# A change to a kernel

A Trainium2 kernel in raw Bass. Each change is traced through the code before it is run; then its result is given, and at the end why.

## The inputs

From the reference program:

~~~python
D_MODEL = 1024
BATCH = 1
SEQ = 128
DEPTH = 1
DEC_BATCH = 1
DEC_SEQ = 512
PAST_LEN = 128
GRID_W = 64
N_HEADS = 8
QK_DIM = 64
V_DIM = 2 * QK_DIM
QK_COLS = N_HEADS * 2 * QK_DIM
V_COLS = N_HEADS * V_DIM
AXIS_DIM = QK_DIM // 2
ROPE_BASE = 10000.0
CONV_W = D_MODEL
CONV_K = 3
N_GROUPS = 4
EXPERTS_PER_GROUP = 4
N_EXPERTS = N_GROUPS * EXPERTS_PER_GROUP
TOP_K = 2
D_EXPERT = 512
Q_BLOCK = 128
IN_COLS = 3 * CONV_W + 2 * QK_COLS + V_COLS + 2 * D_MODEL
EPS = 1e-6
kernel_name = "hybrid_diffusion_conv_diffattn_hmoe_step"
_drawn_inputs = setup_inputs
def setup_inputs(seed: int = 0) -> dict:
    key = jax.random.key(seed)
    ks = jax.random.split(key, 32)
    f32 = jnp.float32
    def nrm(k, shape, scale=1.0):
        return jax.random.normal(k, shape, f32) * scale
    d = D_MODEL
    return {
        "x_prompt": nrm(ks[0], (BATCH, SEQ, d)),
        "x_sample": nrm(ks[1], (DEC_BATCH, DEC_SEQ, d)),
        "cache_k": nrm(ks[2], (DEC_BATCH, DEPTH, PAST_LEN, N_HEADS, 2, QK_DIM)),
        "cache_v": nrm(ks[3], (DEC_BATCH, DEPTH, PAST_LEN, N_HEADS, V_DIM)),
        "c": nrm(ks[4], (DEC_BATCH, d)),
        "c_ctx": nrm(ks[5], (d,)),
        "w_ada": nrm(ks[6], (DEPTH, d, 6 * d), d ** -0.5),
        "b_ada": nrm(ks[7], (DEPTH, 6 * d), 0.02),
        "norm1_g": 1.0 + nrm(ks[8], (DEPTH, d), 0.02),
        "w_in": nrm(ks[9], (DEPTH, d, IN_COLS), d ** -0.5),
        "conv_w": nrm(ks[10], (DEPTH, CONV_K, CONV_W), CONV_K ** -0.5),
        "w_conv_out": nrm(ks[11], (DEPTH, CONV_W, d), CONV_W ** -0.5),
        "q_norm_g": 1.0 + nrm(ks[12], (DEPTH, QK_DIM), 0.02),
        "k_norm_g": 1.0 + nrm(ks[13], (DEPTH, QK_DIM), 0.02),
        "lambda_q1": nrm(ks[14], (DEPTH, QK_DIM), 0.1),
        "lambda_k1": nrm(ks[15], (DEPTH, QK_DIM), 0.1),
        "lambda_q2": nrm(ks[16], (DEPTH, QK_DIM), 0.1),
        "lambda_k2": nrm(ks[17], (DEPTH, QK_DIM), 0.1),
        "subln_g": 1.0 + nrm(ks[18], (DEPTH, V_DIM), 0.02),
        "w_attn_out": nrm(ks[19], (DEPTH, V_COLS, d), V_COLS ** -0.5),
        "w_o": nrm(ks[20], (DEPTH, d, d), d ** -0.5),
        "norm2_g": 1.0 + nrm(ks[21], (DEPTH, d), 0.02),
        "w_grp": nrm(ks[22], (DEPTH, d, N_GROUPS), d ** -0.5),
        "b_grp": nrm(ks[23], (DEPTH, N_GROUPS), 0.01),
        "w_exp": nrm(ks[24], (DEPTH, d, N_EXPERTS), d ** -0.5),
        "b_exp": nrm(ks[25], (DEPTH, N_EXPERTS), 0.01),
        "w1": nrm(ks[26], (DEPTH, N_EXPERTS, d, D_EXPERT), d ** -0.5),
        "w3": nrm(ks[27], (DEPTH, N_EXPERTS, d, D_EXPERT), d ** -0.5),
        "w2": nrm(ks[28], (DEPTH, N_EXPERTS, D_EXPERT, d), D_EXPERT ** -0.5),
    }
def setup_inputs(seed=0):
    import zlib
    import numpy as np
    out = dict(_drawn_inputs(seed))
    spreads = {}
    factors = {'q_norm_g': 6.288,
     'k_norm_g': 2.826,
     'lambda_q1': 8.0,
     'lambda_q2': 4.457,
     'lambda_k2': 3.253,
     'subln_g': 13.319,
     'b_grp': 15.51,
     'b_exp': 14.283,
     'cache_k': 8.0,
     'cache_v': 8.0,
     'norm2_g': 3.943}
    for name, (base, spread) in spreads.items():
        noise = np.random.default_rng([zlib.crc32(name.encode()), seed]).standard_normal(out[name].shape)
        drawn = base * np.exp(spread * noise) if base else spread * noise
        out[name] = __import__('jax').numpy.asarray(drawn.astype(out[name].dtype))
    for name, factor in factors.items():
        out[name] = (out[name] * factor).astype(out[name].dtype)
    return out
~~~

## The kernel

This version passes the check below. Parts that the changes do not touch are left out, as marked.

~~~python
import math
from contextlib import ExitStack
import numpy as np
import concourse.bass as bass
from concourse import mybir
P = 128
D = 1024
N_LAT = 512
N_CTX = 128
T = N_LAT + N_CTX
NT = T // P
CTX = NT - 1
KT = D // P
HEADS = 8
QK = 64
GROUP_HEADS = 4
GROUPS = HEADS // GROUP_HEADS
GW = GROUP_HEADS * P
KEYS = T
# ... lines 20 to 25 left out
SLOT_BITS = 7
CHUNKS = T // SLOTS
CH = 4096
# ... lines 29 to 34 stand in the diff
BIG = 1e30
COL = {}
for _name, _n in (("b_ada", 48), ("g1", 8), ("g2", 8), ("conv", 24), ("subln", 1), ("cT", 16), ("tokid", NT)):
    COL[_name] = (sum(n for _, n in COL.values()), _n)
COLS = sum(n for _, n in COL.values())
ROW = {}
for _name, _n in (("qg", 64), ("kg", 64), ("lam", 256), ("b_route", 20), ("desc", 4), ("ebase", 16)):
# ... lines 42 to 48 stand in the diff
    for c in range(2):
        names += [("in", 2 + c), ("in", 4 + c), ("in", c)]
    for c in range(2):
# ... lines 52 to 66 stand in the diff
            if z:
                jobs.append(("qkT", 2 * NT * g + z - 1, "act"))
        jobs.append(("v", NT * g, "act"))
# ... lines 70 to 76 stand in the diff
    jobs += [("oT", j, "act") for j in range(2 * NT)]
    for n in range(KT):
        jobs += [("gc", n, "act"), ("cv", n, "dve"), ("ga", n, "act"), ("at", n, "dve")]
    for j in range(2 * NT):
        if j:
            jobs.append(("x2T", j - 1, "act"))
        if j >= 3:
            jobs.append(("route", (j - 3) // 2, "dve") if j % 2 else ("rank", (j - 4) // 2, "dve"))
        jobs.append(("wo", j, "dve"))
        if j >= 2 and j % 2 == 0:
            jobs.append(("logitT", (j - 2) // 2, "act"))
    last = NT - 1
    jobs += [("rank", last - 1, "dve"), ("x2T", 2 * last + 1, "act"), ("logitT", last, "act"), ("route", last, "dve"), ("rank", last, "dve")]
    return jobs + [("count", 0, "dve")]
JOBS = psum_jobs()
INDEX = {(kind, n): j for j, (kind, n, _) in enumerate(JOBS)}
EMPTIED = []
_count = {"dve": 0, "act": 0}
for _, _, _who in JOBS:
    _count[_who] += 1
    EMPTIED.append((_who, _count[_who]))
CHUNK_LIST = weight_chunks()
CHUNK = {name: n for n, name in enumerate(CHUNK_LIST)}
PAIRS = 4
ORDER = [PER_GROUP * (k % EGROUPS) + k // EGROUPS for k in range(EXPERTS)]
XG = 4
# ... lines 103 to 109 stand in the diff
        return INDEX[({"conv": "cv", "attn": "at"}[kind], 4 * n + 3)]
    what, part = divmod(n, 2)
    if what in (3, 4):
        return INDEX[("qk", 2 * NT * part + NT * (what - 3) + NT - 1)]
    if what == 5:
        return INDEX[("v", NT * part + NT - 1)]
    return INDEX[({0: "cb", 1: "cc", 2: "cx", 6: "gc", 7: "ga"}[what], 4 * part + 3)]
def build(nc, io):
    f32, i32, u32 = mybir.dt.float32, mybir.dt.int32, mybir.dt.uint32
    ALU, ACT, AX = mybir.AluOpType, mybir.ActivationFunctionType, mybir.AxisListType.X
    mult, add, sub = ALU.mult, ALU.add, ALU.subtract
    with ExitStack() as ctx:
        def sb(name, cols, dt=f32, rows=P):
            return ctx.enter_context(nc.sbuf_tensor(name, [rows, cols], dt))
        def sem(name):
            return ctx.enter_context(nc.semaphore(name))
        ring = sb("weight_ring", W_SLOTS * CH)
        x_sb = sb("x", NT * D)
        cols = sb("cols", COLS)
        rows = sb("rows", ROWS)
        mod = sb("mod", 96)
        rwts = sb("router_weights", KT * 20)
        ident = sb("ident", P)
        ones = sb("ones", P)
        tri = sb("tri", P)
        silu_c = sb("silu_c", 16)
        a1 = sb("scale1_g", 16)
        rowpack = sb("rowpack", 64)
        stat = sb("stat", 5 * NT)
# ... lines 139 to 161 left out
        Z = 10240
        def at(off, n, rows_=P):
            return arena[0:rows_, off:off + n]
        hT = at(0, KT * T).rearrange("p (k t) -> p k t", k=KT)
        o_tok = at(5120, NT * D).rearrange("p (i n) -> p i n", i=NT)
        qT = at(Z, 2560).rearrange("p (h t) -> p h t", h=GROUP_HEADS)
        kT = at(Z + 2560, 3072).rearrange("p (h t) -> p h t", h=GROUP_HEADS)
        v_sb = at(Z + 5632, 3072).rearrange("p (i n) -> p i n", i=NT + 1)
# ... lines 170 to 176 stand in the diff
        kc = at(Z + 16896, 512)
        ropet = at(Z + 8704, 512)
        xn = at(5120, NT * D).rearrange("p (i n) -> p i n", i=NT)
        rowpackT = at(Z, P, 64)
        oT = at(Z, KT * T).rearrange("p (k t) -> p k t", k=KT)
        uT = at(Z + 5120, KT * T).rearrange("p (k t) -> p k t", k=KT)
        mixT = at(5120, KT * T).rearrange("p (k t) -> p k t", k=KT)
        PADW = T + 4
# ... lines 185 to 193 left out
        h2 = at(Z + 5120, NT * D).rearrange("p (i n) -> p i n", i=NT)
        x2T = at(Z, KT * T).rearrange("p (i k t) -> p i k t", i=NT, k=KT)
# ... lines 196 to 200 left out
        e_less, e_exp = at(Z + 15392, NT), at(Z + 15397, NT)
        sums = at(Z + 15402, 2 * NT)
        logitT = [at(Z + 15424 + P * b, P, 20) for b in range(2)]
# ... lines 204 to 209 stand in the diff
        xgT = at(4096, 1024).rearrange("p (k s) -> p k s", k=KT)
        sg = at(Z, 512)
        hh = at(Z + 512, 512)
# ... lines 213 to 217 left out
        slot = [ring[:, CH * s:CH * (s + 1)] for s in range(W_SLOTS)]
        gu_slot = [slot[2], slot[3], slot[0], slot[1]]
        psum = ctx.enter_context(nc.psum_tensor("psum", [P, 4096], f32))
        pair = [psum[:, 1024 * j:1024 * (j + 1)] for j in range(PAIRS)]
        table_psum = pair[PAIRS - 1][:, 512:512 + EXPERTS * CHUNKS]
        weight_psum = pair[PAIRS - 2][:, 512:512 + EXPERTS * CHUNKS]
        def col(name):
            return cols[:, COL[name][0]:COL[name][0] + COL[name][1]]
        def row(name):
            return rows[:, ROW[name][0]:ROW[name][0] + ROW[name][1]]
        rows_dram, h2_dram = io["rows_scratch"], io["h2_scratch"]
        def chunk_src(name):
            kind, n = name
# ... lines 231 to 239 stand in the diff
        s_vc = [sem(f"cached_v_loaded{g}") for g in range(GROUPS)]
        s_w = [sem(f"weights_loaded{s}") for s in range(W_SLOTS)]
        s_job = sem("psum_job_done")
        s_emptied = {"dve": sem("emptied_by_dve"), "act": sem("emptied_by_act")}
        s_pool, s_dve, s_act = sem("pool_steps"), sem("dve_steps"), sem("act_steps")
# ... lines 245 to 250 stand in the diff
        s_sq, s_ss, s_sd, s_zn, s_m1, s_zr = (sem(n) for n in ("qk_squares", "qk_sums", "qk_sqrt", "qk_normed", "qk_cos_part", "qk_roped"))
        s_nk, s_nv = sem("new_k_stored"), sem("new_v_stored")
# ... lines 253 to 279 left out
        def emptied(eng, j):
            who, count = EMPTIED[j]
            eng.wait_ge(s_emptied[who], count)
        def job_done(eng, kind, n):
            eng.wait_ge(s_job, INDEX[(kind, n)] + 1)
        def job_psum(kind, n):
            return pair[INDEX[(kind, n)] % PAIRS]
        def more_chunks(eng, body):
            eng.wait_ge(s_meta, 1)
            total = eng.value_load(meta[0:1, 32:33], min_val=0, max_val=EXPERTS * CHUNKS)
            with eng.If(total > 0):
                with eng.Fori(0, EXPERTS) as e:
                    count = eng.value_load(meta[0:1, bass.ds(e, 1)], min_val=0, max_val=T)
# ... lines 293 to 297 left out
        def _(sp):
            sp.dma_start(cols[:, :], io["cols"]).then_inc(s_cols, 16)
            sp.dma_start(rows[:, :], io["rows"].to_broadcast([P, ROWS])).then_inc(s_rows, 16)
            def load_chunk(n):
# ... lines 302 to 312 stand in the diff
                load_chunk(n)
            sp.wait_ge(s_rowsT, 1)
            sp.dma_start(rows_dram, rowpackT[:, :]).then_inc(s_rowsout, 16)
            sp.wait_ge(s_rowsout, 16)
            for n in range(24, 30):
                load_chunk(n)
            def mod_row(dst, r):
                return sp.dma_start(dst, rows_dram[8 * r:8 * (r + 1), :].rearrange("a b -> (a b)").unsqueeze(0).to_broadcast([P, D]))
            emptied(sp, INDEX[("cb", KT - 1)])
# ... lines 322 to 329 left out
            def load_gate_up(e, b):
                for j, w in enumerate((io["w1"], io["w3"])):
                    sp.dma_start(gu_slot[2 * b + j].rearrange("p (k n) -> p k n", k=KT), up_src(w, e)).then_inc(s_wgu[b], 16)
            def load_down(e, b):
                sp.dma_start(down[b].rearrange("p (k n) -> p k n", k=4), down_src(e)).then_inc(s_wd[b], 16)
            load_gate_up(ORDER[0], 0)
            for i in range(NT - 1):
                sp.wait_ge(s_x2, 2 * i + 2)
                sp.dma_start(io["y_sample"][P * i:P * (i + 1), :], x_sb[:, D * i:D * (i + 1)]).then_inc(s_outx, 16)
                sp.wait_ge(s_h2, i + 1)
                sp.dma_start(h2_dram[P * i:P * (i + 1), :], h2[:, i, :]).then_inc(s_h2out, 16)
            job_done(sp, "wo", 2 * NT - 1)
            load_gate_up(ORDER[1], 1)
            sp.wait_ge(s_xg[0], 16)
            sp.dma_start(io["y_prompt"], x_sb[:, D * CTX:D * NT]).then_inc(s_outx, 16)
# ... lines 345 to 347 left out
            sp.wait_ge(s_h2out, 16 * NT)
            for v in range(2):
                mod_row(gate2[:, v, :], 6 + v).then_inc(s_g2rows, 16)
            for k in range(1, EXPERTS):
                if k + 1 < EXPERTS:
                    sp.wait_ge(s_gu, k)
                    load_gate_up(ORDER[k + 1], (k + 1) % 2)
                if 2 <= k:
                    sp.wait_ge(s_d, 2 * k - 2)
                    load_down(ORDER[k], k % 2)
            def more(e, c, k):
                sp.wait_ge(s_d, k * 2 + 2 * EXPERTS)
                for j, w in enumerate((io["w1"], io["w3"])):
                    sp.dma_start(gu_slot[j].rearrange("p (k n) -> p k n", k=KT), up_src(w, e)).then_inc(s_ofw, 16)
                sp.dma_start(down[0].rearrange("p (k n) -> p k n", k=4), down_src(e)).then_inc(s_ofw, 16)
            more_chunks(sp, more)
            job = sp.value_load(meta[0:1, 32:33], min_val=0, max_val=EXPERTS * CHUNKS)
            sp.wait_ge(s_outx, 16 * NT)
            for b in range(2):
                sp.wait_ge(s_put[b], 16 * EXPERTS)
            with sp.If(job > 0):
                sp.wait_ge(s_ofst, job)
                sp.sem_inc(s_ofst, 1)
            sp.wait_ge(s_nk, 16 * GROUPS)
            sp.wait_ge(s_nv, 16 * GROUPS)
        @block.gpsimd
        def _(pool):
            steps = [0]
            def link(ins):
                steps[0] += 1
                ins.then_inc(s_pool, 1)
                pool.wait_ge(s_pool, steps[0])
# ... lines 380 to 387 left out
            for z in range(2 * NT * GROUPS):
# ... lines 389 to 391 left out
                if zz == 0:
# ... lines 393 to 395 left out
                    pool.dma_start(kc, io["cache_k"][:, GW * g:GW * (g + 1)]).then_inc(s_kc[g], 16)
                    pool.dma_start(v_sb[:, 4, :], io["cache_v"][:, GW * g:GW * (g + 1)]).then_inc(s_vc[g], 16)
# ... lines 398 to 402 left out
                if i == CTX:
                    g_row = row("qg" if which == 0 else "kg")
                    nc.gpsimd.tensor_tensor(qk_r[b].rearrange("p (s d) -> p s d", d=QK), qk_n[b].rearrange("p (s d) -> p s d", d=QK),
                                            g_row.unsqueeze(1).to_broadcast([P, 8, QK]), mult).then_inc(s_zr, 1)
                    if which == 1:
                        pool.wait_ge(s_zr, z + 1)
                        pool.dma_start(io["new_k"][:, GW * g:GW * (g + 1)], qk_r[b]).then_inc(s_nk, 16)
                    continue
                src = qk_n[b].rearrange("p (s x a f) -> p s x a f", s=8, x=2, a=2)
# ... lines 412 to 416 left out
                nc.gpsimd.tensor_tensor(qk_r[b], qk_r[b], qk_s[b], add).then_inc(s_zr, 1)
            def gather(b, index, signal):
                nc.gpsimd.indirect_dma_start(xg[b], None, h2_dram, bass.IndirectOffsetOnAxis(ap=index, axis=0)).then_inc(signal, 16)
            def take_rows(b, lat, ctx_, signal):
                nc.gpsimd.indirect_dma_start(acc_lat[b], None, io["y_sample"], bass.IndirectOffsetOnAxis(ap=lat, axis=0),
                                             bounds_check=N_LAT - 1, oob_is_err=False).then_inc(signal, 16)
                nc.gpsimd.indirect_dma_start(acc_ctx[b], None, io["y_prompt"], bass.IndirectOffsetOnAxis(ap=ctx_, axis=0),
                                             bounds_check=N_CTX - 1, oob_is_err=False).then_inc(signal, 16)
            def put_lat(b, lat, signal):
                nc.gpsimd.indirect_dma_start(io["y_sample"], bass.IndirectOffsetOnAxis(ap=lat, axis=0), acc_lat[b], None,
                                             bounds_check=N_LAT - 1, oob_is_err=False).then_inc(signal, 16)
# ... lines 428 to 473 left out
        def _(act):
            A = nc.scalar.activation
# ... lines 476 to 505 stand in the diff
                b = z % 2
                job_done(act, "qk", z)
                if z >= 2:
                    act.wait_ge(s_zr, z - 1)
                A(qk_s[b], job_psum("qk", z)[:, 0:512], ACT.Square).then_inc(s_sq, 1)
                act.wait_ge(s_ss, z + 1)
                A(qkstat[:, 16 * b + 8:16 * b + 16], qkstat[:, 16 * b:16 * b + 8], ACT.Sqrt, bias=eps[:, :], scale=1.0 / QK).then_inc(s_sd, 1)
            def qkT_copy(z):
                g, zz = divmod(z, 2 * NT)
                which, i = divmod(zz, NT)
                src = job_psum("qkT", z)[:, 0:GW].rearrange("p (h t) -> p h t", h=GROUP_HEADS)
# ... lines 517 to 522 left out
            for g in range(GROUPS):
# ... lines 524 to 527 left out
                def v_copy(i):
                    if i == CTX and g:
                        act.wait_ge(s_nv, 16 * g)
                    ins = evict("v", NT * g + i, v_sb[:, i if i < CTX else 5, :], job_psum("v", NT * g + i)[:, 0:GW])
                    return ins
                v_copy(0)
                qkT_copy(2 * NT * g + 2 * NT - 1)
# ... lines 535 to 542 stand in the diff
                    i = n % NT
                    act.wait_ge(s_aTp, n + 1)
                    if n - 20 * g >= 2:
                        act.wait_ge(s_pv, n - 1)
                    w = KEYS if i < CTX else N_CTX
                    A(aT[n % 2][:, 0:w], psum[:, 3072:3072 + w], ACT.Copy).then_inc(s_aT, 1)
# ... lines 549 to 566 left out
            act.wait_ge(s_emptied["act"], EMPTIED[INDEX[("rowsT", 0)]][1])
            act.sem_inc(s_rowsT, 1)
            act.wait_ge(s_oss, 1)
            A(ostat[:, 40:80], ostat[:, 0:40], ACT.Sqrt, bias=eps[:, :], scale=1.0 / P).then_inc(s_osd, 1)
# ... lines 571 to 576 left out
            for j in range(2 * NT):
                i, half = divmod(j, 2)
                job_done(act, "oT", j)
                A(oT[:, 4 * half:4 * half + 4, P * i:P * (i + 1)], job_psum("oT", j)[:, 0:512].rearrange("p (h t) -> p h t", h=4),
                  ACT.Copy, scale=rowpack[:, 0:1]).then_inc(s_emptied["act"], 1)
# ... lines 582 to 588 left out
            for j in range(2 * NT):
                i, half = divmod(j, 2)
                act.wait_ge(s_x2, j + 1)
                A(h2[:, i, 512 * half:512 * (half + 1)], x_sb[:, D * i + 512 * half:D * i + 512 * (half + 1)], ACT.Square,
                  accum_out=stat[:, j:j + 1]).then_inc(s_x2ss, 1)
                evict("x2T", j, x2T[:, i, 4 * half:4 * half + 4, :], job_psum("x2T", j)[:, 0:512].rearrange("p (k t) -> p k t", k=4))
                if half:
                    act.wait_ge(s_x2sum, i + 1)
                    A(stat[:, 3 * NT + i:3 * NT + i + 1], stat[:, 2 * NT + i:2 * NT + i + 1], ACT.Sqrt, bias=eps[:, :],
                      scale=1.0 / D).then_inc(s_x2sd, 1)
# ... lines 599 to 603 left out
            A(e_exp, e_less, ACT.Exp).then_inc(s_rexp, 1)
            def tokens_T(k):
                act.wait_ge(s_T, k + 1)
                A(xgT.rearrange("p k s -> p (k s)"), psum[:, 0:1024], ACT.Copy).then_inc(s_xgT, 1)
            def gate(k):
                act.wait_ge(s_gu, k + 1)
                A(sg, psum[:, 1024:1536], ACT.Silu).then_inc(s_sg, 1)
            def hidden_T(k):
                act.wait_ge(s_HT, k + 1)
                A(hhT.rearrange("p k s -> p (k s)"), psum[:, 2048:2560], ACT.Copy).then_inc(s_hhT, 1)
# ... lines 614 to 629 left out
        def _(dve):
            V = nc.vector
            steps = [0]
            def link(ins):
# ... lines 634 to 659 stand in the diff
            V.reduce_sum(neglam[:, 0:2], qk_s[0][:, 0:128].rearrange("p (a n) -> p a n", a=2), axis=AX).then_inc(s_lamx, 1)
            dve.wait_ge(s_rope, 16)
            link(V.tensor_scalar(row("qg"), row("qg"), SM_SCALE, None, mult))
            C = ropet[:, 0:256].rearrange("p (i d) -> p i d", i=4)
            S = ropet[:, 256:512].rearrange("p (i x a f) -> p i x a f", i=4, x=2, a=2)
            for w, name in enumerate(("qg", "kg")):
                g = row(name)
                V.tensor_tensor(ropeC[:, 256 * w:256 * (w + 1)].rearrange("p (i d) -> p i d", i=4), C,
                                g.unsqueeze(1).to_broadcast([P, 4, QK]), mult)
# ... lines 669 to 677 left out
            def qk_norm(z):
# ... lines 679 to 683 left out
                V.reduce_sum(ss, qk_s[b].rearrange("p (s d) -> p s d", d=QK), axis=AX).then_inc(s_ss, 1)
# ... lines 685 to 688 left out
                ins = V.tensor_tensor(qk_n[b].rearrange("p (s d) -> p s d", d=QK), job_psum("qk", z)[:, 0:512].rearrange("p (s d) -> p s d", d=QK),
                                      rs.unsqueeze(2).to_broadcast([P, 8, QK]), mult)
                ins.then_inc(s_emptied["dve"], 1)
                emptied(dve, INDEX[("qk", z)])
                if i < CTX:
                    V.tensor_tensor(qk_s[b].rearrange("p (s d) -> p s d", d=QK), qk_n[b].rearrange("p (s d) -> p s d", d=QK),
                                    ropeC[:, 256 * which + 64 * i:256 * which + 64 * (i + 1)].unsqueeze(1).to_broadcast([P, 8, QK]),
                                    mult).then_inc(s_m1, 1)
                dve.sem_inc(s_zn, 1)
            items = 20
# ... lines 699 to 706 stand in the diff
                    V.tensor_scalar(o_tok[:, i, P * h:P * (h + 1)], psum[:, 3840:3968], sm[:, 8 * (n % 4) + 6:8 * (n % 4) + 7], None,
                                    mult).then_inc(s_o, 1)
                def mix(n):
# ... lines 710 to 717 left out
                    V.scalar_tensor_tensor(out=amix[n % 2][:, 0:w], in0=prob[n % 2][:, 1, 0:w], scalar=st[:, 2:3],
                                           in1=prob[n % 2][:, 0, 0:w], op0=mult, op1=add).then_inc(s_mix, 1)
                for m in range(items + 3):
# ... lines 721 to 723 left out
                    if m < items:
# ... lines 725 to 727 left out
                        st = sm[:, 8 * (n % 4):8 * (n % 4) + 8]
                        dve.wait_ge(s_scores, n + 1)
                        S2 = psum[:, base:base + 2 * KEYS].rearrange("p (c k) -> p c k", c=2)[:, :, 0:w]
# ... lines 731 to 737 stand in the diff
            V.scalar_tensor_tensor(out=rp[:, 1], in0=m6[:, 4], scalar=1.0, in1=col("g2").unsqueeze(1).to_broadcast([P, 2, KT]), op0=add, op1=mult)
            V.tensor_copy(rp[:, 2], m6[:, 3])
            V.tensor_copy(rp[:, 3], m6[:, 5]).then_inc(s_rowpack, 1)
# ... lines 741 to 743 left out
            for v in range(2):
                link(V.tensor_tensor(rw_fold[:, v], rw, rp[:, 2, v].unsqueeze(2).to_broadcast([P, KT, 20]), mult))
                link(V.reduce_sum(r_part[:, 20 * v:20 * (v + 1)], rw_fold[:, v].rearrange("p k n -> p n k"), axis=AX))
                link(V.tensor_tensor(rw_fold[:, v], rw, rp[:, 1, v].unsqueeze(2).to_broadcast([P, KT, 20]), mult))
            dve.sem_inc(s_rpart, 1)
            job_done(dve, "rbias", 0)
            V.tensor_tensor(r_bias.rearrange("p (v n) -> p v n", v=2), job_psum("rbias", 0)[:, 0:40].rearrange("p (v n) -> p v n", v=2),
                            row("b_route").unsqueeze(1).to_broadcast([P, 2, 20]), add).then_inc(s_emptied["dve"], 1)
# ... lines 752 to 761 left out
            for i in range(NT):
                ov = o_tok[:, i, :].rearrange("p (h n) -> p h n", h=HEADS)
                V.tensor_tensor(ov, ov, ostat[:, 8 * i:8 * i + 8].unsqueeze(2).to_broadcast([P, HEADS, P]), mult).then_inc(s_on, 1)
# ... lines 765 to 775 left out
            for n in range(KT):
# ... lines 777 to 781 left out
                V.tensor_tensor(t_m[b][:, N_LAT + 3:T + 3], ps[:, N_LAT:T], t_cc[b][:, N_LAT:T], mult).then_inc(s_emptied["dve"], 1)
# ... lines 783 to 789 left out
                V.tensor_tensor(uT[:, n, N_LAT:T], ps[:, N_LAT:T], t_cv[b][:, N_LAT + 2:T + 2], mult).then_inc(s_emptied["dve"], 1)
            for n in range(KT):
                emptied(dve, INDEX[("gc", n)])
                job_done(dve, "cv", n)
                V.tensor_tensor(mixT[:, n, :], job_psum("cv", n)[:, 0:T], t_gc, mult).then_inc(s_emptied["dve"], 1)
# ... lines 795 to 798 left out
                V.tensor_tensor(t_at, job_psum("at", n)[:, 0:T], t_ga, mult).then_inc(s_emptied["dve"], 1)
                emptied(dve, INDEX[("at", n)])
                V.tensor_tensor(mixT[:, n, :], mixT[:, n, :], t_at, add).then_inc(s_mixT, 1)
# ... lines 802 to 806 left out
            def residual(j):
# ... lines 808 to 811 left out
                V.tensor_tensor(t_wo, job_psum("wo", j)[:, 0:512], gate1[:, int(i == CTX), 512 * n:512 * (n + 1)],
                                mult).then_inc(s_emptied["dve"], 1)
                emptied(dve, INDEX[("wo", j)])
                xs = x_sb[:, D * i + 512 * n:D * i + 512 * (n + 1)]
                V.tensor_tensor(xs, xs, t_wo, add).then_inc(s_x2, 1)
            def rstd(i):
                return stat[:, 4 * NT + i:4 * NT + i + 1]
            def x2_rstd(i):
                dve.wait_ge(s_x2ss, 2 * i + 2)
                V.tensor_tensor(stat[:, 2 * NT + i:2 * NT + i + 1], stat[:, 2 * i:2 * i + 1], stat[:, 2 * i + 1:2 * i + 2],
                                add).then_inc(s_x2sum, 1)
# ... lines 823 to 828 left out
            def h2_shifted(i):
                V.tensor_tensor(h2[:, i, :], h2[:, i, :], mod2[:, 1, int(i == CTX), :], add).then_inc(s_h2, 1)
# ... lines 831 to 840 left out
            def choose(i):
# ... lines 842 to 847 left out
                V.scalar_tensor_tensor(out=logit, in0=job_psum("route", i)[:, 0:20], scalar=rstd(i), in1=r_bias[:, 20 * v:20 * (v + 1)],
                                       op0=mult, op1=add).then_inc(s_emptied["dve"], 1)
# ... lines 850 to 863 left out
                V.tensor_tensor(tile_both(i), tile_masks(i)[:, 0, :], tile_masks(i)[:, 1, :], add).then_inc(s_mask, 1)
# ... lines 865 to 875 left out
            def places(i):
                job_done(dve, "rank", i)
                work = rt[i][:, 68:100].rearrange("p (j e) -> p j e", j=2)
                V.tensor_tensor(work, tile_masks(i), job_psum("rank", i)[:, 0:16].unsqueeze(1).to_broadcast([P, 2, 16]),
                                mult).then_inc(s_emptied["dve"], 1)
# ... lines 881 to 912 left out
            V.tensor_scalar(idxp[:, :], table_psum, float(PAIRS_ALL), None, add).then_inc(s_pairs, 1)
# ... lines 914 to 916 left out
            V.tensor_copy(counts, job_psum("count", 0)[:, 0:16]).then_inc(s_emptied["dve"], 1)
# ... lines 918 to 920 left out
            V.tensor_scalar(is_ctx[:, :], idx[:, :], float(N_LAT), None, ALU.is_ge).then_inc(s_rows_of, 1)
# ... lines 922 to 958 left out
            def slot_gates(flag):
                V.scalar_tensor_tensor(out=gated, in0=gate2[:, 1, :], scalar=flag, in1=gate2[:, 0, :], op0=mult,
                                       op1=add).then_inc(s_gate, 1)
            def add_rows(k, b, landed=None):
                dve.wait_ge(s_gate, k + 1)
                for half in range(2):
                    dve.wait_ge(s_d, k * 2 + (half + 1))
                    part = gated[:, 512 * half:512 * (half + 1)]
                    V.tensor_tensor(part, psum[:, 2560 + 512 * half:3072 + 512 * half], part, mult).then_inc(s_prod, 1)
                    dve.wait_ge(s_prod, k * 2 + (half + 1))
# ... lines 969 to 973 left out
                V.tensor_tensor(acc_ctx[b], acc_ctx[b], gated, add).then_inc(s_y, 1)
# ... lines 975 to 989 left out
        def _(pe):
            mm, tr = nc.tensor.matmul, nc.tensor.transpose
            def open_job(kind, n):
                j = INDEX[(kind, n)]
                if j >= PAIRS:
                    emptied(pe, j - PAIRS)
                return pair[j % PAIRS]
            def chunk(name):
                n = CHUNK[name]
                pe.wait_ge(s_w[n % W_SLOTS], 16 * (n // W_SLOTS + 1))
# ... lines 1000 to 1031 stand in the diff
                ps = open_job(kind, n)
                for k in range(KT):
                    last = mm(ps[:, 0:512], hT[:, k, P * i:P * (i + 1)], w[:, k, :], start=(k == 0), stop=(k == KT - 1))
                last.then_inc(s_job, 1)
            def qk_T(z):
                ps = open_job("qkT", z)
                pe.wait_ge(s_zr, z + 1)
                for h in range(GROUP_HEADS):
                    last = tr(ps[:, P * h:P * (h + 1)], qk_r[z % 2][:, P * h:P * (h + 1)], ident[:, :])
                last.then_inc(s_job, 1)
            items = 20
            for g in range(GROUPS):
# ... lines 1044 to 1050 left out
                w = chunk(("in", 10 + g))
                tok_job("v", NT * g, w, 0)
                qk_T(2 * NT * g + 2 * NT - 1)
                ps = open_job("kcT", g)
                pe.wait_ge(s_kc[g], 16)
                for h in range(GROUP_HEADS):
                    last = tr(ps[:, P * h:P * (h + 1)], kc[:, P * h:P * (h + 1)], ident[:, :])
# ... lines 1058 to 1066 stand in the diff
                    h, i = divmod(m, NT)
                    if n >= 2:
                        pe.wait_ge(s_exp, n - 1)
# ... lines 1070 to 1074 left out
                    for j, (c, lo, hi, key) in enumerate(parts):
# ... lines 1076 to 1105 left out
            tr(ps[0:64, 0:P], rowpack[:, :], ident[:, :]).then_inc(s_job, 1)
            ps = open_job("rbias", 0)
            pe.wait_ge(s_rpart, 1)
            mm(ps[:, 0:40], ones[:, :], r_part, start=True, stop=True).then_inc(s_job, 1)
            def feat_job(kind, n, w, src):
# ... lines 1111 to 1114 left out
                last.then_inc(s_job, 1)
# ... lines 1116 to 1119 left out
            for j in range(2 * NT):
                i, half = divmod(j, 2)
# ... lines 1122 to 1126 left out
                last.then_inc(s_job, 1)
# ... lines 1128 to 1140 left out
            def x2_T(j):
                i, half = divmod(j, 2)
                ps = open_job("x2T", j)
                pe.wait_ge(s_x2, j + 1)
                for t in range(4):
                    lo = D * i + 512 * half + P * t
                    last = tr(ps[:, P * t:P * (t + 1)], x_sb[:, lo:lo + P], ident[:, :])
                last.then_inc(s_job, 1)
            def logit_T(i):
# ... lines 1150 to 1154 left out
                last.then_inc(s_job, 1)
            def route(i):
                ps = open_job("route", i)
                emptied(pe, INDEX[("logitT", i)])
                tr(ps[:, 0:20], logitT[i % 2], ident[0:20, 0:20]).then_inc(s_job, 1)
            def rank(i):
# ... lines 1161 to 1165 left out
                last.then_inc(s_job, 1)
# ... lines 1167 to 1174 left out
            for j in range(2 * NT):
# ... lines 1176 to 1183 left out
                wo_part(j, ps, 1).then_inc(s_job, 1)
# ... lines 1185 to 1193 left out
            ps = open_job("count", 0)
            pe.wait_ge(s_rexp_in, 1)
            mm(ps[:, 0:16], ones[:, :], rt[NT - 1][:, 48:64], start=True, stop=True).then_inc(s_job, 1)
            emptied(pe, INDEX[("count", 0)])
# ... lines 1198 to 1204 stand in the diff
                pe.wait_ge(loaded, value)
                for j in range(2):
                    w = gu_slot[2 * b + j].rearrange("p (k n) -> p k n", k=KT)
                    for t in range(KT):
                        last = mm(psum[:, 1024 + 512 * j:1536 + 512 * j], xgT[:, t, :], w[:, t, :], start=(t == 0), stop=(t == KT - 1))
                last.then_inc(s_gu, 1)
# ... lines 1211 to 1217 stand in the diff
                if not first:
                    pe.wait_ge(s_prod, k * 2)
                if loaded is not None:
                    pe.wait_ge(loaded, value)
                w = down[b].rearrange("p (k n) -> p k n", k=4)
                for half in range(2):
                    for t in range(4):
                        last = mm(psum[:, 2560 + 512 * half:3072 + 512 * half], hhT[:, t, :], w[:, t, 512 * half:512 * (half + 1)],
# ... lines 1226 to 1262 left out
def rope_tables():
    grid_w, axis = 64, QK // 2
# ... lines 1265 to 1271 left out
def kernel(**inputs):
# ... lines 1273 to 1278 left out
    cT = np.stack([by_partition(x["c"][0]), by_partition(x["c_ctx"])], axis=2).reshape(P, 16)
# ... lines 1280 to 1293 left out
    io = {name: nc.dram_tensor("in_" + name, a.shape, f32, kind="ExternalInput").ap() for name, a in arrays.items()}
    outs = {"y_prompt": (N_CTX, D), "y_sample": (N_LAT, D), "new_k": (P, D), "new_v": (P, D)}
    for name, shape in outs.items():
        io[name] = nc.dram_tensor(name, shape, f32, kind="ExternalOutput").ap()
    for name, shape, dt in (("rows_scratch", (64, P), f32), ("h2_scratch", (T, D), f32), ("y_scratch", (PAIRS_ALL, D), f32),
                            ("table_scratch", (SLOTS, EXPERTS * CHUNKS), u32)):
        io[name] = nc.dram_tensor(name, shape, dt, kind="Internal").ap()
# ... lines 1301 to 1304 left out
~~~

## The check

Each version is built for the chip and then run in the instruction-level simulator with its race detector on. The run must end, and the outputs must be finite and agree with the reference within bounds. A version can fail by a data race, a semaphore race, a deadlock, NaN or inf, wrong values, a read of memory that it has not written, or a refusal by the build. The simulator fills memory that was never written with NaN and refuses most reads of bytes that still belong to an earlier tile. The race detector takes semaphore waits and drains, with what follows from them, as order. Queue order serves between TensorE's matmuls and transposes, except in the row-tile case below; on another engine it does not order a compute instruction's write after an earlier compute instruction's read, whatever the distance. It also counts as data races, when nothing orders them, two engines on one PSUM bank and 32-partition quadrant, reads included; two matmuls from different row tiles of one tiling mode into one bank and quadrant; and two Pool instructions in which different Q7 cores both read or both write the same 16 partitions, the cores being counted from each operand's start partition. A wait on an engine's compute instruction covers its earlier compute instructions. Most reads of SBUF or PSUM bytes last written under another tensor's name are refused, padding included.

## Change 1, to the kernel above

~~~diff
--- before.py
+++ after.py
@@ -29,6 +29,9 @@
 PAIR_ROWS = 1024
 PAIRS_ALL = 2 * PAIR_ROWS
 W_SLOTS = 4
+ACT_TILES = 3
+LANE = 64
+ADA_PAIRS = [(0, 2), (1, 3), (4, 5), (6, 7), (8, 9), (10, 11)]
 EPS = 1e-6
 LAM_INIT = 0.8 - 0.6 * math.exp(0.0)
 SM_SCALE = 1.0 / math.sqrt(QK)
@@ -42,7 +45,7 @@
     ROW[_name] = (sum(n for _, n in ROW.values()), _n)
 ROWS = sum(n for _, n in ROW.values())
 def weight_chunks():
-    names = [("ada", n) for n in range(4)]
+    names = [("ada", n) for pair in ADA_PAIRS[0:2] for n in pair]
     for g in range(GROUPS):
         names += [("in", 6 + g), ("in", 8 + g), ("in", 10 + g)]
         names += [("ada", 4 + 4 * g + n) for n in range(4)]
@@ -52,15 +55,10 @@
         names += [("in", 12 + c), ("conv", c), ("in", 14 + c), ("attn", c)]
     return names + [("o", 0), ("o", 1)]
 def psum_jobs():
-    def ada(lo):
-        made = []
-        for n in range(lo, lo + 4):
-            made.append(("ada", n, "act"))
-            if n > lo:
-                made.append(("adaT", n - 1, "dve"))
-        return made + [("adaT", lo + 3, "dve")]
-    jobs = ada(0)
-    jobs += [("xT", k, "dve" if k % 2 == 0 else "act") for k in range(KT)]
+    def xT(k):
+        return ("xT", k, "dve" if k % 2 == 0 else "act")
+    jobs = [("ada", 0, "act"), xT(1), ("adaT", 0, "dve"), xT(0), xT(3), ("ada", 1, "act"), xT(2), ("adaT", 1, "dve")]
+    jobs += [xT(k) for k in (5, 4, 7, 6)]
     for g in range(GROUPS):
         for z in range(2 * NT):
             jobs.append(("qk", 2 * NT * g + z, "dve"))
@@ -70,7 +68,7 @@
         jobs.append(("qkT", 2 * NT * g + 2 * NT - 1, "act"))
         jobs.append(("kcT", g, "act"))
         jobs += [("v", NT * g + i, "act") for i in range(1, NT)]
-        jobs += ada(4 + 4 * g)
+        jobs += [("ada", 2 + 2 * g, "act"), ("ada", 3 + 2 * g, "act"), ("adaT", 2 + 2 * g, "dve"), ("adaT", 3 + 2 * g, "dve")]
     jobs += [("rowsT", 0, "act"), ("rbias", 0, "dve")]
     for n in range(KT):
         jobs += [("cc", n, "act"), ("cx", n, "dve"), ("cb", n, "dve")]
@@ -103,7 +101,7 @@
 def last_use(name):
     kind, n = name
     if kind == "ada":
-        return INDEX[name]
+        return INDEX[("ada", next(p for p, pair in enumerate(ADA_PAIRS) if n in pair))]
     if kind == "o":
         return INDEX[("wo", 2 * NT - 2 + n)]
     if kind in ("conv", "attn"):
@@ -170,7 +168,7 @@
         prob = [at(Z + 8704 + 1280 * b, 1280).rearrange("p (c k) -> p c k", c=2) for b in range(2)]
         amix = [at(Z + 11264 + 640 * b, 640) for b in range(2)]
         aT = [at(Z + 12544 + 640 * b, 640) for b in range(2)]
-        ada_rows = [at(Z + 9984 + 512 * b, 512, 2) for b in range(2)]
+        ada_rows = [at(Z + 9984 + 512 * b, 512) for b in range(2)]
         qk_n = [at(Z + 13824 + 512 * b, 512) for b in range(2)]
         qk_s = [at(Z + 14848 + 512 * b, 512) for b in range(2)]
         qk_r = [at(Z + 15872 + 512 * b, 512) for b in range(2)]
@@ -204,6 +202,7 @@
         counts, over, scan, scan2 = at(Z + 15680, 16), at(Z + 15696, 16), at(Z + 15712, 32), at(Z + 15744, 32)
         down = [at(5120, CH), at(Z + 10240, CH)]
         hots = sb("slot_one_hots", (NT - 2) * 2 * SLOTS)
+        lanes_c = hots[:, 0:KT * LANE].rearrange("p (k l) -> p k l", l=LANE)
         slot_hot = [t.rearrange("p (j s) -> p j s", j=2) for t in [hots[:, 2 * SLOTS * i:2 * SLOTS * (i + 1)] for i in range(NT - 2)] + [ropeS[:, 0:2 * SLOTS], ropeS[:, 2 * SLOTS:4 * SLOTS]]]
         pair_hot = [at(Z + 15776 + 160 * b, 2 * EXPERTS * CHUNKS).rearrange("p (j e) -> p j e", j=2) for b in range(2)]
         xg = [at(1024 * b, 1024) for b in range(XG)]
@@ -231,9 +230,9 @@
             w = {"ada": io["w_ada"], "in": io["w_in"], "conv": io["w_conv_out"], "attn": io["w_attn_out"], "o": io["w_o"]}[kind]
             return w[:, 512 * n:512 * (n + 1)].rearrange("(k p) n -> p k n", p=P)
         def up_src(w, e):
-            return w[e].rearrange("(k p) n -> p k n", p=P)
+            return w[e].rearrange("(p k) n -> p k n", p=P)
         def down_src(e):
-            return io["w2"][e].rearrange("(k p) n -> p k n", p=P)
+            return io["w2"][e].rearrange("(p k) n -> p k n", p=P)
         s_cols, s_rows, s_rope, s_rwts = sem("cols_loaded"), sem("rows_loaded"), sem("rope_loaded"), sem("router_loaded")
         s_x = sem("x_loaded")
         s_kc = [sem(f"cached_k_loaded{g}") for g in range(GROUPS)]
@@ -245,6 +244,7 @@
         s_const = sem("constants_made")
         s_silu, s_siluc = sem("silu_act"), sem("silu_c_made")
         s_mod1 = sem("mod1_ready")
+        s_lanes, s_early = sem("lanes_zeroed"), [sem(f"early_ada_loaded{p}") for p in range(2)]
         s_xss, s_xsd, s_xrs, s_xn = sem("x_squares"), sem("x_sqrt"), sem("x_rstd"), sem("xn_ready")
         s_lamx, s_lame = sem("lam_sums"), sem("lam_exp")
         s_ropek = sem("rope_tables")
@@ -302,11 +302,15 @@
                 if n >= W_SLOTS:
                     sp.wait_ge(s_job, last_use(CHUNK_LIST[n - W_SLOTS]) + 1)
                 sp.dma_start(slot[n % W_SLOTS].rearrange("p (k n) -> p k n", k=KT), chunk_src(CHUNK_LIST[n])).then_inc(s_w[n % W_SLOTS], 16)
-            load_chunk(0)
             sp.dma_start(x_sb[:, 0:4 * D].rearrange("p (i n) -> p i n", i=4), io["x_sample"].rearrange("(i p) n -> p i n", p=P)).then_inc(s_x, 16)
             sp.dma_start(x_sb[:, 4 * D:], io["x_prompt"]).then_inc(s_x, 16)
-            for n in range(1, 4):
-                load_chunk(n)
+            for p in range(2):
+                for half in range(2):
+                    for c in range(2):
+                        n = 2 * p + c
+                        part = slot[n].rearrange("p (k n) -> p k n", k=KT)[:, 4 * half:4 * half + 4, :]
+                        src = chunk_src(CHUNK_LIST[n])[:, 4 * half:4 * half + 4, :]
+                        sp.dma_start(part, src).then_inc(s_w[n] if half else s_early[p], 16)
             sp.dma_start(ropet, io["rope"]).then_inc(s_rope, 16)
             sp.dma_start(rwts[:, :], io["w_route"]).then_inc(s_rwts, 16)
             for n in range(4, 24):
@@ -476,30 +480,37 @@
             def evict(kind, n, out, in_, func=ACT.Copy):
                 job_done(act, kind, n)
                 return A(out, in_, func).then_inc(s_emptied["act"], 1)
-            def ada_copy(n):
-                if n >= 2:
-                    job_done(act, "adaT", n - 2)
-                evict("ada", n, ada_rows[n % 2][:, :], job_psum("ada", n)[0:2, 0:512])
+            def ada_copy(p):
+                if p >= 2:
+                    job_done(act, "adaT", p - 2)
+                evict("ada", p, ada_rows[p % 2][:, :], job_psum("ada", p)[:, 0:512])
+            def xT_copy(k):
+                act.wait_ge(s_mod1, k // 4 + 1)
+                job_done(act, "xT", k)
+                for v, (lo, hi) in enumerate(((0, N_LAT), (N_LAT, T))):
+                    last = A(hT[:, k, lo:hi], job_psum("xT", k)[:, lo:hi], ACT.Identity, bias=mod[:, 2 * k + v:2 * k + v + 1],
+                             scale=a1[:, 2 * k + v:2 * k + v + 1])
+                last.then_inc(s_emptied["act"], 1)
             act.wait_ge(s_cols, 16)
-            A(silu_c[:, :], col("cT"), ACT.Silu).then_inc(s_siluc, 1)
+            A(silu_c[:, :], col("cT"), ACT.Silu).then_inc(s_silu, 1)
+            act.wait_ge(s_silu, 1)
+            act.wait_ge(s_lanes, 1)
+            A(lanes_c[:, :, 0:2], silu_c[:, :].rearrange("p (k v) -> p k v", v=2), ACT.Copy).then_inc(s_siluc, 1)
             act.wait_ge(s_x, 32)
-            for i in range(NT):
+            for i in range(ACT_TILES):
                 A(xn[:, i, :], x_sb[:, D * i:D * (i + 1)], ACT.Square, accum_out=stat[:, i:i + 1]).then_inc(s_xss, 1)
             act.wait_ge(s_xss, NT)
             act.wait_ge(s_const, 4)
             A(stat[:, NT:2 * NT], stat[:, 0:NT], ACT.Sqrt, bias=eps[:, :], scale=1.0 / D).then_inc(s_xsd, 1)
             act.wait_ge(s_xrs, 1)
-            for i in range(NT):
+            for i in range(ACT_TILES):
                 A(xn[:, i, :], x_sb[:, D * i:D * (i + 1)], ACT.Copy, scale=stat[:, 2 * NT + i:2 * NT + i + 1]).then_inc(s_xn, 1)
-            for n in range(4):
-                ada_copy(n)
-            act.wait_ge(s_mod1, 1)
-            for k in range(1, KT, 2):
-                job_done(act, "xT", k)
-                for v, (lo, hi) in enumerate(((0, N_LAT), (N_LAT, T))):
-                    last = A(hT[:, k, lo:hi], job_psum("xT", k)[:, lo:hi], ACT.Identity, bias=mod[:, 2 * k + v:2 * k + v + 1],
-                             scale=a1[:, 2 * k + v:2 * k + v + 1])
-                last.then_inc(s_emptied["act"], 1)
+            ada_copy(0)
+            xT_copy(1)
+            xT_copy(3)
+            ada_copy(1)
+            xT_copy(5)
+            xT_copy(7)
             act.wait_ge(s_lamx, 1)
             A(neglam[:, 2:4], neglam[:, 0:2], ACT.Exp).then_inc(s_lame, 1)
             def qk_stats(z):
@@ -535,8 +546,8 @@
                 evict("kcT", g, kT[:, :, N_LAT:KEYS], job_psum("kcT", g)[:, 0:GW].rearrange("p (h t) -> p h t", h=GROUP_HEADS))
                 for i in range(1, NT):
                     v_copy(i)
-                for n in range(4):
-                    ada_copy(4 + 4 * g + n)
+                for n in range(2):
+                    ada_copy(2 + 2 * g + n)
                 emptied(act, INDEX[("v", NT * g + CTX)])
                 act.dma_start(io["new_v"][:, GW * g:GW * (g + 1)], v_sb[:, 5, :]).then_inc(s_nv, 16)
                 def probs_T(n):
@@ -634,26 +645,45 @@
                 steps[0] += 1
                 ins.then_inc(s_dve, 1)
                 dve.wait_ge(s_dve, steps[0])
+            V.memset(lanes_c, 0.0).then_inc(s_lanes, 1)
             V.memset(eps[:, :], EPS).then_inc(s_const, 1)
+            dve.wait_ge(s_x, 32)
+            for i in range(ACT_TILES, NT):
+                x_i = x_sb[:, D * i:D * (i + 1)]
+                link(V.tensor_tensor(xn[:, i, :], x_i, x_i, mult))
+                V.reduce_sum(stat[:, i:i + 1], xn[:, i, :], axis=AX).then_inc(s_xss, 1)
             dve.wait_ge(s_xsd, 1)
             V.reciprocal(stat[:, 2 * NT:3 * NT], stat[:, NT:2 * NT]).then_inc(s_xrs, 1)
-            def ada_copy(n):
-                job_done(dve, "adaT", n)
-                V.tensor_tensor(mod[:, 8 * n:8 * n + 8].rearrange("p (n v) -> p n v", v=2),
-                                job_psum("adaT", n)[:, 0:8].rearrange("p (n v) -> p n v", v=2),
-                                col("b_ada")[:, 4 * n:4 * n + 4].unsqueeze(2).to_broadcast([P, 4, 2]), add).then_inc(s_emptied["dve"], 1)
-            for n in range(4):
-                ada_copy(n)
-            emptied(dve, INDEX[("adaT", 3)])
-            V.scalar_tensor_tensor(out=a1[:, :].rearrange("p (k v) -> p k v", v=2), in0=mod[:, 16:32].rearrange("p (k v) -> p k v", v=2),
-                                   scalar=1.0, in1=col("g1").unsqueeze(2).to_broadcast([P, KT, 2]), op0=add, op1=mult).then_inc(s_mod1, 1)
-            dve.wait_ge(s_mod1, 1)
-            for k in range(0, KT, 2):
+            dve.wait_ge(s_xrs, 1)
+            for i in range(ACT_TILES, NT):
+                V.tensor_scalar(xn[:, i, :], x_sb[:, D * i:D * (i + 1)], stat[:, 2 * NT + i:2 * NT + i + 1], None, mult).then_inc(s_xn, 1)
+            def ada_copy(p):
+                job_done(dve, "adaT", p)
+                made = job_psum("adaT", p)[:, 0:512].rearrange("p (t l v) -> p l t v", t=4, v=2)
+                for lane, n in enumerate(ADA_PAIRS[p]):
+                    last = V.tensor_tensor(mod[:, 8 * n:8 * n + 8].rearrange("p (n v) -> p n v", v=2), made[:, LANE // 2 * lane],
+                                           col("b_ada")[:, 4 * n:4 * n + 4].unsqueeze(2).to_broadcast([P, 4, 2]), add)
+                last.then_inc(s_emptied["dve"], 1)
+            def first_scale(p):
+                ada_copy(p)
+                emptied(dve, INDEX[("adaT", p)])
+                V.scalar_tensor_tensor(out=a1[:, 8 * p:8 * p + 8].rearrange("p (k v) -> p k v", v=2),
+                                       in0=mod[:, 16 + 8 * p:24 + 8 * p].rearrange("p (k v) -> p k v", v=2), scalar=1.0,
+                                       in1=col("g1")[:, 4 * p:4 * p + 4].unsqueeze(2).to_broadcast([P, 4, 2]), op0=add,
+                                       op1=mult).then_inc(s_mod1, 1)
+                dve.wait_ge(s_mod1, p + 1)
+            def xT_copy(k):
                 job_done(dve, "xT", k)
                 for v, (lo, hi) in enumerate(((0, N_LAT), (N_LAT, T))):
                     last = V.tensor_scalar(hT[:, k, lo:hi], job_psum("xT", k)[:, lo:hi], a1[:, 2 * k + v:2 * k + v + 1],
                                            mod[:, 2 * k + v:2 * k + v + 1], mult, add)
                 last.then_inc(s_emptied["dve"], 1)
+            first_scale(0)
+            xT_copy(0)
+            xT_copy(2)
+            first_scale(1)
+            xT_copy(4)
+            xT_copy(6)
             dve.wait_ge(s_rows, 16)
             lamrow = row("lam").rearrange("p (a b n) -> p a b n", a=2, b=2)
             link(V.tensor_tensor(qk_s[0][:, 0:128].rearrange("p (a n) -> p a n", a=2), lamrow[:, :, 0, :], lamrow[:, :, 1, :], mult))
@@ -699,8 +729,8 @@
             for g in range(GROUPS):
                 for zz in range(2 * NT):
                     qk_norm(2 * NT * g + zz)
-                for n in range(4):
-                    ada_copy(4 + 4 * g + n)
+                for n in range(2):
+                    ada_copy(2 + 2 * g + n)
                 def o_copy(n):
                     h, i = divmod(n, NT)
                     dve.wait_ge(s_pv, n + 1)
@@ -731,7 +761,7 @@
                         V.reduce_max(st[:, 0:2], S2, axis=AX, negate=True).then_inc(s_max, 1)
                     if 1 <= m <= items:
                         mix(n - 1)
-            emptied(dve, INDEX[("adaT", 11)])
+            emptied(dve, INDEX[("adaT", 5)])
             m6 = mod[:, :].rearrange("p (s k v) -> p s v k", s=6, v=2)
             rp = rowpack[:, :].rearrange("p (s v k) -> p s v k", s=4, v=2)
             V.tensor_copy(rp[:, 0], m6[:, 2])
@@ -1000,32 +1030,46 @@
                 return slot[n % W_SLOTS].rearrange("p (k n) -> p k n", k=KT)
             pe.wait_ge(s_const, 4)
             pe.wait_ge(s_siluc, 1)
-            sc = silu_c[:, :].rearrange("p (k v) -> p k v", v=2)
-            def ada(n):
-                ps = open_job("ada", n)
-                w = chunk(("ada", n))
-                for k in range(KT):
-                    last = mm(ps[0:2, 0:512], sc[:, k, :], w[:, k, :], start=(k == 0), stop=(k == KT - 1))
+            def ada_part(p, ps, half, srcs):
+                for k in range(4 * half, 4 * half + 4):
+                    for lane, w in enumerate(srcs):
+                        last = mm(ps[LANE * lane:LANE * (lane + 1), 0:512], lanes_c[:, k, :], w[:, k, :], start=(k == 0), stop=(k == KT - 1))
+                return last
+            def ada(p):
+                ps = open_job("ada", p)
+                srcs = [chunk(("ada", n)) for n in ADA_PAIRS[p]]
+                ada_part(p, ps, 0, srcs)
+                ada_part(p, ps, 1, srcs).then_inc(s_job, 1)
+            def ada_T(p):
+                ps = open_job("adaT", p)
+                emptied(pe, INDEX[("ada", p)])
+                for t in range(4):
+                    last = tr(ps[:, P * t:P * (t + 1)], ada_rows[p % 2][:, P * t:P * (t + 1)], ident[:, :])
                 last.then_inc(s_job, 1)
-            def ada_T(n):
-                ps = open_job("adaT", n)
-                emptied(pe, INDEX[("ada", n)])
-                for t in range(4):
-                    last = tr(ps[:, 2 * t:2 * t + 2], ada_rows[n % 2][:, P * t:P * (t + 1)], ident[0:2, 0:2])
-                last.then_inc(s_job, 1)
-            def ada_all(lo):
-                for n in range(lo, lo + 4):
-                    ada(n)
-                    if n > lo:
-                        ada_T(n - 1)
-                ada_T(lo + 3)
-            ada_all(0)
-            pe.wait_ge(s_xn, NT)
-            for k in range(KT):
+            def early_ada(p):
+                ps = open_job("ada", p)
+                srcs = [slot[2 * p + c].rearrange("p (k n) -> p k n", k=KT) for c in range(2)]
+                pe.wait_ge(s_early[p], 32)
+                ada_part(p, ps, 0, srcs)
+                for n in ADA_PAIRS[p]:
+                    chunk(("ada", n))
+                ada_part(p, ps, 1, srcs).then_inc(s_job, 1)
+            def x_T(k):
                 ps = open_job("xT", k)
+                pe.wait_ge(s_xn, NT)
                 for i in range(NT):
                     last = tr(ps[:, P * i:P * (i + 1)], xn[:, i, P * k:P * (k + 1)], ident[:, :])
                 last.then_inc(s_job, 1)
+            early_ada(0)
+            x_T(1)
+            ada_T(0)
+            x_T(0)
+            x_T(3)
+            early_ada(1)
+            x_T(2)
+            ada_T(1)
+            for k in (5, 4, 7, 6):
+                x_T(k)
             for k in range(KT):
                 emptied(pe, INDEX[("xT", k)])
             def tok_job(kind, n, w, i):
@@ -1058,9 +1102,12 @@
                 last.then_inc(s_job, 1)
                 for i in range(1, NT):
                     tok_job("v", NT * g + i, w, i)
-                ada_all(4 + 4 * g)
+                for p in (2 + 2 * g, 3 + 2 * g):
+                    ada(p)
+                for p in (2 + 2 * g, 3 + 2 * g):
+                    ada_T(p)
                 for n in range(4):
-                    emptied(pe, INDEX[("adaT", 7 + 4 * g)] - n)
+                    emptied(pe, INDEX[("adaT", 3 + 2 * g)] - n)
                 pe.wait_ge(s_vc[g], 16)
                 def scores(n):
                     m = n - items * g
@@ -1198,7 +1245,8 @@
             def tokens_T(k, gathered, value, b):
                 pe.wait_ge(gathered, value)
                 for t in range(KT):
-                    last = tr(psum[:, P * t:P * (t + 1)], xg[b][:, P * t:P * (t + 1)], ident[:, :])
+                    every = xg[b].rearrange("p (q k) -> p k q", k=KT)
+                    last = tr(psum[:, P * t:P * (t + 1)], every[:, t, :], ident[:, :])
                 last.then_inc(s_T, 1)
             def gate_up(k, loaded, value, b):
                 pe.wait_ge(s_xgT, k + 1)
@@ -1211,7 +1259,8 @@
             def hidden_T(k):
                 pe.wait_ge(s_hh, k + 1)
                 for t in range(4):
-                    last = tr(psum[:, 2048 + P * t:2048 + P * (t + 1)], hh[:, P * t:P * (t + 1)], ident[:, :])
+                    every = hh.rearrange("p (q k) -> p k q", k=4)
+                    last = tr(psum[:, 2048 + P * t:2048 + P * (t + 1)], every[:, t, :], ident[:, :])
                 last.then_inc(s_HT, 1)
             def down_proj(k, loaded, value, b, first=False):
                 pe.wait_ge(s_hhT, k + 1)
~~~

### Trace

1. The hunks, in order.
- New constants `ACT_TILES`, `LANE`, `ADA_PAIRS`.
- Chunk list opens ada0, ada2, ada1, ada3.
- `psum_jobs`: new opening order, and four ada jobs per group instead of eight.
- `last_use` maps an ada chunk to its pair.
- `ada_rows` grows from 2 to 128 partitions.
- `lanes_c` is a new view of `hots`.
- `up_src` and `down_src` become `(p k)`.
- New `s_lanes`, `s_early[0..1]`.
- SP loads slots 0-3 in halves.
- ACT: lanes copy, three x tiles, interleaved copies, two `ada_copy` per group.
- DVE: lanes memset, x tiles 3 and 4, `first_scale`, two `ada_copy` per group, wait on adaT 5.
- PE: two-lane ada matmuls, new opening order, group tail, strided expert transposes.

2. Does `lanes_c` fit, and who writes it? `pair_hot` takes 160 columns = 2·16·CHUNKS, so CHUNKS = 5 and SLOTS = 640/5 = 128. `hots` has 3·2·128 = 768 columns and `lanes_c` takes 8·64 = 512. `V.memset(lanes_c, 0.0).then_inc(s_lanes, 1)` writes all of it under the name of `hots`. ACT passes `wait_ge(s_silu, 1)` and `wait_ge(s_lanes, 1)` before filling columns 0:2, and PE passes `wait_ge(s_siluc, 1)` before reading. Besides its definition, the `then_inc(s_silu, 1)` on the Silu activation into `silu_c` and ACT's `wait_ge(s_silu, 1)`, no other printed line uses `s_silu`. The later writes of `slot_hot` are left out.

3. Can the early weight waits pass too soon? For p=0, half 0 of slots 0 and 1 gives `s_early[0]` 2·16, and `pe.wait_ge(s_early[p], 32)` is the full count. Half 1 gives `s_w[0]` and `s_w[1]` 16 each. `chunk(("ada", 0))` has CHUNK 0 and waits `s_w[0] >= 16`; ada2 has CHUNK 1. For p=1, ada1 and ada3 sit in slots 2 and 3, matching `slot[2 * p + c]`. Chunks 4 and 5 are issued after `s_job >= 1`, chunks 6 and 7 after `s_job >= 6`, so no second increment can meet the wait for 16.

4. Two engines now increment `s_xss` and `s_xn`. ACT gives 3 and DVE gives 2 to each, and both waits ask for NT = 5, the total. On DVE the square into `xn[:, i, :]` is linked before `reduce_sum` reads it. The rewrite of `xn` by `tensor_scalar` follows `dve.wait_ge(s_xrs, 1)`, a wait on the reciprocal that covers the earlier reduces and the scalar operand. DVE reads `x_sb` behind `wait_ge(s_x, 32)`. ACT rewrites its three tiles after `s_xss >= 5`.

5. Do the job list and the engine orders agree? Indices: 0 ada0 (act), 1 xT1 (act), 2 adaT0 (dve), 3 xT0 (dve), 4 xT3 (act), 5 ada1 (act), 6 xT2 (dve), 7 adaT1 (dve), 8 xT5, 9 xT4, 10 xT7, 11 xT6. PE issues that order. ACT empties 0, 1, 4, 5, 8, 10 and DVE empties 2, 3, 6, 7, 9, 11, both ascending, so the `EMPTIED` counts hold. The opening shrinks from 16 to 12 jobs and each group loses 4, so later jobs keep their pair modulo 4.

6. Is there a cycle? ACT's `xT_copy(1)` needs `s_mod1 >= 1`, which needs job 2, which needs job 0 emptied, done earlier by ACT. Job 5 needs job 1 emptied. Job 7 needs jobs 3 and 5 emptied; ACT reaches job 5 after job 4, which needs only job 0. `xT_copy(5)` needs `s_mod1 >= 2`, which needs job 7. Every wait points at an earlier index, so the opening runs through.

7. Two accumulation groups interleave in one bank: `ps[0:64, 0:512]` and `ps[64:128, 0:512]`, each with `start=(k == 0)`. Does the second start clear the first group's bits? The Trainium skill, PSUM — Partial Sum Buffer, states that a first matmul clears the bank only on the quadrants it writes and that groups in different quadrants are independent. Lane 0 writes quadrants 0-1 and lane 1 writes 2-3. Both contract over 128 rows, so they are column tiles, not row tiles. The Trainium skill, TensorE: Matmul & The Clock Gate, allows tile positions at 0, 32, 64 and 96. No other matmul stands between the halves of `early_ada`. All 128 partitions are written, so ACT's read of `[:, 0:512]` meets no unwritten bytes.

8. Does `mod` get the right columns? After the transposes, column 128t + r holds row r of `ada_rows`, with r = 64·lane + v. The view `(t l v)` with t=4, v=2 has l=64, and `made[:, 32 * lane]` starts at 64·lane. Chunk n lands in `mod[:, 8n:8n+8]`. `first_scale(0)` reads `mod[:, 16:24]`, chunk 2 of pair (0, 2); `first_scale(1)` reads 24:32, chunk 3 of pair (1, 3). Copies for k < 4 use `mod[:, 0:8]` and `a1[:, 0:8]`; k = 7 uses columns 14-15 behind `s_mod1 >= 2`. `emptied(dve, INDEX[("adaT", p)])` orders the read after both lane writes.

9. `ada_rows` spans Z+9984 to Z+11008, inside `prob[1]`, clear of `ropet` (ends Z+9216) and `xn` (ends at Z). Reuse is guarded by `job_done(act, "adaT", p - 2)`: p=2 waits adaT0, p=5 waits adaT3. The overlap with `prob[1]` runs through PE: adaT precedes `scores` in queue order, and ada4 follows group 0's attention. The waits inside that attention loop are partly left out; the wider tile is written at the same point under the same `evict` wait.

10. Group tail. Chunks 7-10 are ada4-7 in slots 3, 0, 1, 2. `ada(2)` needs chunks 7 and 8, freed by ada1's job and the last q job; `ada(3)` needs 9 and 10, freed by the last k job and the last v job, all earlier on PE. Chunk 11 waits for job ("ada", 2). `emptied(pe, INDEX[("adaT", 3 + 2 * g)] - n)` for n = 0..3 covers four consecutive jobs, hence all four PSUM pairs, before the scores. adaT 5 is the last ada job, as the DVE wait says.

11. Expert layout. With `(p k)`, partition p, block t holds weight row 8p+t. `every[:, t, :]` picks columns 8q+t, which the transpose puts on partition q, so the contraction indices match. For `w2`, 512 = 128·4 gives row 4p+t against `hh` columns 4q+t. The step of 8 or 4 elements stays within the partition's row. SP's `more` uses the same sources; PE's overflow body is left out.

12. Weighing. No step ends in a fault: the counts are totals, the orders agree and the indices match. The riskiest new access is the interleaved pair of accumulation groups in one bank, closed by the output slice `ps[LANE * lane:LANE * (lane + 1), 0:512]`, which keeps them in separate quadrants. What remains open is the left-out code around `s_silu`, `slot_hot` and the overflow path. The version is expected to pass.

Verdict before the run: it passes the check (chance of passing: 82 in 100).

### Result

The version passed the check. It also gave the right result on a Trainium2 chip.

## Why change 1 passed

A near version deadlocked:

~~~text
DeadlockException: Deadlock detected!
simulate(): machine quiescent with 8 timeline(s) still parked — deadlock:
  Core 0: DVE waits for an instruction of its own.
  The program has branches, so an instruction said to be still to come may never run.
  Core 0: DVE is stuck at I-1686 (TensorScalarPtr, kernel.py:670): emptied_by_dve (Sem114) is 1 and must be >= 2. DVE I-1690 (TensorScalarPtr, kernel.py:678) would add 1, but comes 3 instructions after this wait, on the same engine; 82 more instructions would add to it.
[cut]
~~~

From that version to this one:

~~~diff
--- before.py
+++ after.py
@@ -58,6 +58,6 @@
     def xT(k):
         return ("xT", k, "dve" if k % 2 == 0 else "act")
-    jobs = [("ada", 0, "act"), xT(0), ("adaT", 0, "dve"), xT(1), ("ada", 1, "act"), xT(2), xT(3), ("adaT", 1, "dve")]
-    jobs += [xT(k) for k in range(4, KT)]
+    jobs = [("ada", 0, "act"), xT(1), ("adaT", 0, "dve"), xT(0), xT(3), ("ada", 1, "act"), xT(2), ("adaT", 1, "dve")]
+    jobs += [xT(k) for k in (5, 4, 7, 6)]
     for g in range(GROUPS):
         for z in range(2 * NT):
@@ -1047,10 +1047,9 @@
                     last = tr(ps[:, P * t:P * (t + 1)], ada_rows[p % 2][:, P * t:P * (t + 1)], ident[:, :])
                 last.then_inc(s_job, 1)
-            def early_ada(p, between):
+            def early_ada(p):
                 ps = open_job("ada", p)
                 srcs = [slot[2 * p + c].rearrange("p (k n) -> p k n", k=KT) for c in range(2)]
                 pe.wait_ge(s_early[p], 32)
                 ada_part(p, ps, 0, srcs)
-                between()
                 for n in ADA_PAIRS[p]:
                     chunk(("ada", n))
@@ -1062,15 +1061,13 @@
                     last = tr(ps[:, P * i:P * (i + 1)], xn[:, i, P * k:P * (k + 1)], ident[:, :])
                 last.then_inc(s_job, 1)
-            def nothing():
-                return None
-            early_ada(0, nothing)
+            early_ada(0)
+            x_T(1)
+            ada_T(0)
             x_T(0)
-            ada_T(0)
-            x_T(1)
-            early_ada(1, nothing)
-            for k in (2, 3):
-                x_T(k)
+            x_T(3)
+            early_ada(1)
+            x_T(2)
             ada_T(1)
-            for k in range(4, KT):
+            for k in (5, 4, 7, 6):
                 x_T(k)
             for k in range(KT):
~~~

The fragile place is the opening job list. By the code's own rule, `EMPTIED` numbers each engine's jobs in `psum_jobs` order, so an engine must increment `s_emptied` in that order, and a wait on its own count must be met by increments it has already issued.

In `first_scale(0)`, DVE runs `ada_copy(0)`, which adds 1, then `emptied(dve, INDEX[("adaT", p)])`. The list `("ada", 0, "act"), xT(1), ("adaT", 0, "dve"), xT(0)` makes adaT 0 DVE's first job, so the wait asks for 1 and passes. DVE's counts run adaT0 1, xT0 2, xT2 3, adaT1 4, xT4 5, xT6 6, as DVE issues them. PE's `x_T(1)`, `ada_T(0)`, `x_T(0)` follows the list, so `s_job` agrees too.

The near version listed `xT(0)`, a DVE job, before `("adaT", 0, "dve")`. The same wait then asked for 2 after one increment, which is the message: `emptied_by_dve` "is 1 and must be >= 2". By the message's line numbers, 670 and 678, the stuck I-1686 is the `scalar_tensor_tensor` into `a1`, and I-1690 is the last `tensor_scalar` of `xT_copy(0)`, which stands behind the wait and needs `a1`. The DVE lines are the same in both versions; the list order alone protects them here. The near version on a chip: not run.

The trace in hindsight. Step 5 decided it: DVE empties jobs 2, 3, 6, 7, 9, 11 in ascending order.

Step 6 has two false phrases, both harmless. "Every wait points at an earlier index": ACT's `xT_copy(1)`, job 1, waits `s_mod1 >= 1`, which needs job 2; no cycle forms, since job 2 needs job 0 emptied, not job 1. "needs only job 0": job 4 also passes `pe.wait_ge(s_xn, NT)`.

Steps 2, 9 and 11 rested partly on left-out lines (`slot_hot`, the attention waits, PE's overflow body). The pass settles those for the paths these inputs reach; whether the overflow path ran is not shown. The chip run bears out step 7's two lanes in one bank.

To carry over. When a change reorders a job list from which per-engine semaphore counts are derived, write out each engine's jobs in list order and compare with the order in which that engine's code increments. Check above all that a wait on the engine's own count is met by increments issued before it.
